# A change to a kernel

A Trainium2 kernel in raw Bass. Each change is traced through the code before it is run; then its result is given, and at the end why.

## The inputs

From the reference program:

~~~python
D_MODEL = 1024
BATCH = 1
SEQ = 512
DEPTH = 1
D_MIX = D_MODEL
C_CONV = D_MIX // 2
C_POOL = D_MIX - C_CONV
CONV_HEADS = 8
CONV_WIDTH = 31
POOL_WINDOWS = (2, 4, 8, 16)
N_POOL_GROUPS = len(POOL_WINDOWS)
POOL_GROUP = C_POOL // N_POOL_GROUPS
D_IN = 2 * C_CONV + C_POOL
D_FF = ((8 * D_MODEL // 3 + 255) // 256) * 256
RMS_EPS = 1e-6
LN_EPS = 1e-5
DEPTH_2 = 2
CHUNK = 64
Q_BLOCK = 128
N_A_LAYERS = DEPTH_2 // 2
N_B_LAYERS = DEPTH_2 - N_A_LAYERS
HEAD_DIM = 64
FOX_HEADS = D_MODEL // HEAD_DIM
DIFF_HEADS = D_MODEL // (2 * HEAD_DIM)
DIFF_V_DIM = 2 * HEAD_DIM
D_FF_2 = 2816
CONV_WIDTH_2 = 3
ROPE_THETA = 10000.0
RMS_EPS_2 = 1e-5
DN_ALPHA = (2 * DEPTH_2) ** 0.25
DN_BETA = (8 * DEPTH_2) ** -0.25
_drawn_inputs = setup_inputs
def setup_inputs(seed=0):
    out = dict(first_inputs(seed))
    for name, value in second_inputs(seed + 1).items():
        if name != "x":
            out[name + "_2"] = value
    return out
def setup_inputs(seed=0):
    import zlib
    import numpy as np
    out = dict(_drawn_inputs(seed))
    spreads = {}
    factors = {'b_in': 5.846, 'ln_b': 5.491, 'b_subln_g_2': 8.0, 'ffn_conv_b_2': 6.331}
    for name, (base, spread) in spreads.items():
        noise = np.random.default_rng([zlib.crc32(name.encode()), seed]).standard_normal(out[name].shape)
        drawn = base * np.exp(spread * noise) if base else spread * noise
        out[name] = __import__('jax').numpy.asarray(drawn.astype(out[name].dtype))
    for name, factor in factors.items():
        out[name] = (out[name] * factor).astype(out[name].dtype)
    return out
~~~

## The kernel

This version passes the check below. Parts that the changes do not touch are left out, as marked.

~~~python
from contextlib import ExitStack, contextmanager
import numpy as np
import concourse.bass as bass
from concourse import mybir
P = 128
S = 512
D = 1024
DT = D // P
QT = S // P
C_CONV = 512
CT = C_CONV // P
TAPS = 31
WINDOWS = (2, 4, 8, 16)
PAD = 16
# ... lines 15 to 17 left out
HEAD = 64
FOX_HEADS = D // HEAD
DIFF_HEADS = D // (2 * HEAD)
CHUNK = 64
RMS_EPS, LN_EPS, SUB_EPS = 1e-6, 1e-5, 1e-5
ALPHA = 4.0 ** 0.25
LAMBDA_INIT = 0.8 - 0.6 * float(np.exp(-0.3))
MASKED = -1.0e30
UNITS = DT
# ... lines 27 to 38 left out
SPLIT = 2
STAGES = {}
_item, _turn = 0, DT
for _name, _n, _t in (("in", 12, 12), ("out", 8, 8), ("gu0", 2 * FT, 2 * FT), ("down0", 8 * len(DOWN), 8),
                      ("qkv1", 4 * UNITS, 4 * UNITS), ("out1", 8, 8), ("gu1", 2 * FT, 2 * FT),
                      ("down1", 8 * len(DOWN), 8), ("qkv2", 4 * UNITS, 4 * UNITS), ("out2", 8, 8),
                      ("gu2", 2 * FT, 2 * FT), ("down2", 8 * len(DOWN), 8), ("back", 0, 8)):
# ... lines 46 to 51 stand in the diff
for _name, _n in (("g_mix", 8), ("b_in", 12), ("b_dw", 4), ("ln_g", 4), ("ln_b", 4), ("s_pool", 4),
                  ("g_ffn", 8), ("g_final", 8), ("ln_attn_g_2", 16), ("ln_attn_b_2", 16),
                  ("ln_ffn_g_2", 16), ("ln_ffn_b_2", 16), ("b_subln_g_2", 1)):
    ROWS0[_name] = (_row, _n)
    _row += _n
ROWS_OF = [_row, TAPS * CT, 2 * 44, 2 * 44, 2 * 44, 2 * 44]
class Nth:
    def __init__(self, base, it=0, per=0):
        if isinstance(it, int):
            base, it, per = base + it * per, 0, 0
        self.base, self.it, self.per = base, it, per
    def __add__(self, k):
        return Nth(self.base + k, self.it, self.per)
    def times(self, m, k=0):
        return Nth(self.base * m + k, self.it, self.per * m)
    def n(self, k=0):
        return self.base + k if isinstance(self.it, int) else self.it * self.per + (self.base + k)
    def slot(self, size):
        assert self.per % size == 0
        return self.base % size
    def round(self, size, k=0):
        if isinstance(self.it, int):
            return self.base // size + k
        assert self.per % size == 0
        return self.it * (self.per // size) + (self.base // size + k)
class Chain:
    def __init__(self, eng, sem):
        self.eng, self.sem, self.count, self.it, self.per = eng, sem, 0, None, 0
    def did(self, ins):
        ins.then_inc(self.sem, 1)
        self.count += 1
    def sync(self):
        if self.it is None:
            self.eng.wait_ge(self.sem, self.count)
        else:
            self.eng.wait_ge(self.sem, self.it * self.per + self.count)
    def link(self, ins):
        self.did(ins)
        self.sync()
# ... lines 91 to 98 left out
def two_blocks(nc, A, out):
    ctx = ExitStack()
    with ctx:
        def sb(name, shape, dt=F32, stack=None):
            return (stack or ctx).enter_context(nc.sbuf_tensor(name, shape, dt))
        def pb(name, dt=F32):
            return ctx.enter_context(nc.psum_tensor(name, [P, 512], dt))
        def sem(name):
            return ctx.enter_context(nc.semaphore(name))
        def sems(name, n):
            return [sem(f"{name}{i}") for i in range(n)]
        xres = sb("xres", [P, DT, S])
        XH = sb("XH", [P, DT, S], F32R)
        XL = sb("XL", [P, DT, S], F32R)
        raw = sb("raw", [P, RAW, DT, P])
        WH = sb("WH", [P, SPLIT, DT, P], F32R)
        WL = sb("WL", [P, SPLIT, DT, P], F32R)
        par = sb("par", [P, 6 * P])
        ident = sb("ident", [P, P])
# ... lines 118 to 121 left out
        small = sb("small", [P, 96])
        tmp = [work[:, 0, :], work[:, 1, :]]
        ssum, ssq, rstd, mean = (work[:, i, :] for i in (2, 3, 4, 5))
        first = ExitStack()
        xin = sb("xin", [P, QT, D], stack=first)
        prow = sb("prow", [P, 6, P], stack=first)
        upad = sb("upad", [P, CT, TAPS - 1 + S], stack=first)
        sig = sb("sig", [P, 2, S], stack=first)
        vconv = sb("vconv", [P, CT, S], stack=first)
        ppad = sb("ppad", [P, CT, PAD + S], stack=first)
        psums = sb("psums", [P, 2, PAD + S], stack=first)
# ... lines 133 to 138 stand in the diff
        ffn = ExitStack()
        HH = sb("HH", [P, FT, S], F32R, stack=ffn)
        HL = sb("HL", [P, FT, S], F32R, stack=ffn)
        act_g = sb("act_g", [P, 2, S], stack=ffn)
        hid = sb("hid", [P, 2, S], stack=ffn)
        ffn.close()
        att = ExitStack()
        QKH = sb("QKH", [P, 2, 2, S], F32R, stack=att)
        QKL = sb("QKL", [P, 2, 2, S], F32R, stack=att)
        VH = sb("VH", [P, 2, S], F32R, stack=att)
        VL = sb("VL", [P, 2, S], F32R, stack=att)
# ... lines 150 to 168 left out
        yout = sb("yout", [P, 2 * QT, S], stack=back)
        back.close()
        lam_row = [small[0:1, 40:42], small[0:1, 42:44], small[0:1, 44:45]]
        bank = [pb("bank0"), pb("bank1")]
        sc = [pb("score0"), pb("score1")]
# ... lines 174 to 179 stand in the diff
        rope_in = sem("rope_in")
        w_landed = sems("w_landed", RAW)
        first_map = sem("first_map")
        w_hi = sem("w_hi")
        w_lo = sem("w_lo")
        item_done = sem("item_done")
        bank_read = sems("bank_read", 2)
        consts = sem("consts")
        turned_x = sem("turned_x")
        turned_par = sem("turned_par")
        par_ok = sem("par_ok")
        dv = sem("dv")
        av = sem("av")
        gv = sem("gv")
        sum_tiles = sem("sum_tiles")
        stats_done = sem("stats_done")
        var_ready = sem("var_ready")
        rstd_ready = sem("rstd_ready")
        xn_ready = sem("xn_ready")
        x_hi = sem("x_hi")
        x_lo = sem("x_lo")
# ... lines 201 to 206 stand in the diff
        h_lo = sems("h_lo", 2)
        g_act = sem("g_act")
        ff_lin = sems("ff_lin", 2)
        gate_done = sem("gate_done")
# ... lines 211 to 233 left out
        y_turned = sem("y_turned")
        y_out = sem("y_out")
        slots = [*h_lo, *hid_ready, *ex, *pt_l, *o_read, qk_lo, sub_lo]
        def pcol(name, t):
# ... lines 238 to 243 stand in the diff
            return w.rearrange("(k p) n -> p k n", p=P)
        w_in, w_out0 = cols(A["w_in"][0]), cols(A["w_out"][0])
        w_gate, w_up = cols(A["w_gate"][0]), cols(A["w_up"][0])
        a_in, a_out = cols(A["a_w_in_2"][0]), cols(A["a_w_out_2"][0])
        kv_w, b_q, b_out = cols(A["kv_w_2"]), cols(A["b_w_q_2"][0]), cols(A["b_w_out_2"][0])
        ff_in = [cols(A["ffn_w_in_2"][i]) for i in range(2)]
        downs = [cols(A["w_down"][0])] + [cols(A["ffn_w_out_2"][i]) for i in range(2)]
# ... lines 251 to 264 left out
        def _(sp):
            def load(g, src, kt=DT):
                if not (isinstance(g.it, int) and g.base < RAW):
                    sp.wait_ge(w_lo, g.n(1 - RAW))
                sp.dma_start(raw[:, g.slot(RAW), 0:kt, 0:src.shape[2]], src).then_inc(w_landed[g.slot(RAW)], 16)
            def stage(name, times, per, source):
                with sp.Fori(0, times) as it:
                    for j in range(per):
                        load(Nth(STAGES[name][0] + j, it, per), *source(it, j))
# ... lines 274 to 284 stand in the diff
                return source
            def pairs(wa, wb, first_b=0):
                def source(it, j):
                    return ((wa, wb)[j % 2][:, :, bass.ds(it * 2 * P + (j // 2 + (first_b if j % 2 else 0)) * P, P)],)
# ... lines 289 to 297 left out
            sp.wait_ge(item_done, STAGES["qkv1"][0])
            sp.dma_start(wf[:, :, :], a_in[:, :, 3 * D:3 * D + FOX_HEADS]).then_inc(wf_in, 16)
            sp.dma_start(small[0:FOX_HEADS, 48:49], A["a_b_f_2"].rearrange("o h -> h o")).then_inc(wf_in, 16)
            def units(name, wq, wk, wv):
                with sp.Fori(0, UNITS) as it:
                    for j in range(4):
                        g = Nth(STAGES[name][0] + j, it, 4)
                        if j < 2 and name == "qkv2":
                            src = (wq, wk)[j]
                            sp.wait_ge(w_lo, g.n(1 - RAW))
                            sp.dma_start(raw[:, g.slot(RAW), :, 0:HEAD],
                                         src[:, :, bass.ds(it * HEAD, HEAD)]).then_inc(first_map, 16)
                            sp.wait_ge(first_map, it * 32 + 16 * (j + 1))
                            sp.dma_start(raw[:, g.slot(RAW), :, HEAD:P],
                                         src[:, :, bass.ds(it * HEAD + D // 2, HEAD)]).then_inc(w_landed[g.slot(RAW)], 16)
# ... lines 313 to 334 left out
        def _(pool):
            own = Chain(pool, gv)
            def low(g, kt=DT):
                pool.wait_ge(w_hi, g.n(1))
                s = g.slot(SPLIT)
                pool.tensor_tensor(WL[:, s, 0:kt, :], raw[:, g.slot(RAW), 0:kt, :], WH[:, s, 0:kt, :].bitcast(F32),
                                   ALU.subtract).then_inc(w_lo, 1)
            pool.memset(ident[:, :], 0.0).then_inc(consts, 1)
# ... lines 343 to 346 left out
            for c in range(CT):
                pool.memset(ppad[:, c, 0:PAD], 0.0).then_inc(consts, 1)
                pool.memset(upad[:, c, 0:TAPS - 1], 0.0).then_inc(consts, 1)
            for c in range(2):
                pool.memset(psums[:, c, 0:PAD], 0.0).then_inc(consts, 1)
# ... lines 352 to 359 left out
            pool.tensor_copy(identb[:, :], ident[:, :]).then_inc(consts, 1)
            for n, q in enumerate(slots):
                pool.memset(small[:, 64 + n:65 + n], 0.0).then_inc(q, OPEN)
            def lows_of_x(m, src):
                for t in range(DT):
                    pool.wait_ge(x_hi, DT * m + t + 1)
                    pool.tensor_tensor(XL[:, t, :], src(t), XH[:, t, :].bitcast(F32),
                                       ALU.subtract).then_inc(x_lo, 1)
# ... lines 368 to 378 stand in the diff
                    own.link(pool.tensor_tensor(dst[:, PAD:], src[:, PAD:], src[:, PAD - d:PAD + S - d], ALU.add))
                    src, d, side = dst, 2 * d, 1 - side
# ... lines 381 to 386 stand in the diff
                                   ALU.subtract).then_inc(pool_lo, 1)
            for c in range(CT):
                pool.wait_ge(cv_hi, c + 1)
                pool.tensor_tensor(XL[:, c, :], vconv[:, c, :], XH[:, c, :].bitcast(F32),
                                   ALU.subtract).then_inc(cv_lo, 1)
            def lows(name, times, per):
                with pool.Fori(0, times) as it:
                    for j, kt in enumerate(loop_with_sizes(name, per)):
                        low(Nth(STAGES[name][0] + j + 2, it, per), kt)
            def lows_of_hidden(name, layer):
                with pool.Fori(0, FT // 2) as it:
                    for j in range(2):
# ... lines 399 to 402 left out
                        pool.tensor_tensor(HL[:, bass.ds(it * 2 + j, 1), :], hid[:, j:j + 1, :],
                                           HH[:, bass.ds(it * 2 + j, 1), :].bitcast(F32), ALU.subtract).then_inc(h_lo[j], 1)
# ... lines 405 to 422 left out
            def unit_lows(iu, au):
                for j in range(4):
# ... lines 425 to 428 left out
                    if j < 2 and iu is not None:
                        pool.wait_ge(qk_hi, iu.times(2, 2 * UNITS + j).n(1))
                        pool.tensor_tensor(QKL[:, iu.slot(2), j, :], qk[:, :], QKH[:, iu.slot(2), j, :].bitcast(F32),
                                           ALU.subtract).then_inc(qk_lo, 1)
# ... lines 433 to 441 left out
        def _(pe):
            def product(out_, wh, wl, xh, xl, start, stop):
                pe.matmul(out_, wh, xl, start=start, stop=False)
                pe.matmul(out_, wh, xh, start=False, stop=False)
                return pe.matmul(out_, wl, xh, start=False, stop=stop)
            def step(g, b, hi, lo, k0, k, kt, start, stop):
                if k == 0:
                    pe.wait_ge(w_lo, g.n(1))
                s = g.slot(SPLIT)
                mm = product(bank[b][:, :], WH[:, s, k, :], WL[:, s, k, :], hi[:, k0 + k, :], lo[:, k0 + k, :],
                             start and k == 0, stop and k == kt - 1)
                if k == kt - 1:
                    mm.then_inc(item_done, 1)
            def item(g, b, hi, lo, k0, kt, start, stop):
                for k in range(kt):
# ... lines 457 to 477 stand in the diff
                    for j in range(4):
                        whole(name, j, it, x=x)
            def normed(m):
                return lambda k: pe.wait_ge(x_lo, DT * m + k + 1)
            def down(name, layer):
                for q in h_lo:
                    pe.wait_ge(q, (layer + 1) * FT // 2 + OPEN)
# ... lines 485 to 491 left out
            def stats(m, centred):
                pe.wait_ge(sum_tiles, DT * (m + 1))
                mm = pe.matmul(sc[0][:, :], ones[:, :], ssq, start=True, stop=True)
                if centred:
                    mm = pe.matmul(sc[1][:, :], ones[:, :], ssum, start=True, stop=True)
                mm.then_inc(stats_done, 1)
            pe.wait_ge(consts, 3)
            pe.wait_ge(x_in, 16 * QT)
            for t in range(DT):
                if t >= 2:
                    pe.wait_ge(bank_read[t % 2], t // 2)
# ... lines 503 to 518 stand in the diff
                    pe.wait_ge(pool_out, i - 1)
                pe.matmul(tb[i % 2][:, :], wpool[:, i, :], ypool[:, i, :], start=True, stop=True).then_inc(pool_mm, 1)
            pe.wait_ge(cv_sum, CT)
# ... lines 522 to 528 stand in the diff
            stats(2, False)
            pe.wait_ge(wf_in, 32)
            for k in range(DT):
                pe.wait_ge(xn_ready, 2 * DT + k + 1)
                mm = pe.matmul(sc[0][0:FOX_HEADS, :], wf[:, k, :], xres[:, k, :], start=(k == 0), stop=(k == DT - 1))
            mm.then_inc(gate_done, 1)
            def unit_steps(name, u, ready=None):
# ... lines 536 to 551 left out
            def turn_v(name, layer, u):
                pe.wait_ge(bank_read[0], u.times(4, STAGES[name][1] + 2).round(2, 1))
                bank_free(u.times(4, STAGES[name][1] + 3))
                for q in range(QT):
                    mm = pe.transpose(bank[1][:, q * P:(q + 1) * P], vt[:, q * P:(q + 1) * P], ident[:, :])
                mm.then_inc(v_turned, 1)
# ... lines 558 to 567 left out
            def turn_map(b, used, src, i):
                pe.wait_ge(pn[b], used.n(1))
                pe.wait_ge(pt_l[b], used.n() + OPEN)
                for j in range(i + 1):
                    mm = pe.transpose(tb[b][:, j * P:(j + 1) * P], src[:, j * P:(j + 1) * P], ident[:, :])
                mm.then_inc(t_done[b], 1)
            def attend(e, slot, turn):
                pe.wait_ge(o_read[e], turn.n() + OPEN)
                for j in range(QT):
                    mm = product(ob[e][:, j * P:], VH[:, slot, j * P:(j + 1) * P], VL[:, slot, j * P:(j + 1) * P],
# ... lines 578 to 596 left out
            def fox_slot(u):
                slot = u.slot(2)
                def work_of(sl):
                    if sl == 1:
                        turn_v("qkv1", 0, u)
                    if sl < 8:
# ... lines 603 to 606 left out
                        rows = slice(HEAD * (sl % 2), HEAD * (sl % 2) + HEAD)
# ... lines 608 to 617 left out
            def fox_part(iu, au):
                if au is None:
                    unit_steps_fed("qkv1", 2)
                elif iu is None:
                    def ready(k):
# ... lines 623 to 636 left out
            def diff_slot(u):
                slot = u.slot(2)
                first = 4 * UNITS
                def work_of(sl):
# ... lines 641 to 644 left out
                    if sl < 8:
                        if sl == 0:
                            pe.wait_ge(qk_lo, u.times(2, 2).n() + OPEN)
                        rows = slice(HEAD * (sl % 2), HEAD * (sl % 2) + HEAD)
# ... lines 649 to 661 left out
            def diff_part(iu, au):
                if au is None:
                    unit_steps_fed("qkv2", 4)
                    pe.wait_ge(lam_a, 1)
                    pe.matmul(tb[0][:, 0:1], ones[0:1, :], lam_row[2], start=True, stop=True).then_inc(lam_b, 1)
                    pe.wait_ge(lam_d, 1)
                elif iu is None:
                    def ready(k):
# ... lines 670 to 681 left out
            stats(6, True)
            pe.wait_ge(x_hi, 7 * DT)
            for n in range(2 * QT):
                u = Nth(STAGES["back"][1] + n)
                bank_free(u)
                for k in range(4):
                    mm = pe.transpose(bank[u.slot(2)][:, k * P:(k + 1) * P],
                                      xres[:, n % 2 * 4 + k, n // 2 * P:(n // 2 + 1) * P], ident[:, :])
                mm.then_inc(y_turned, 1)
# ... lines 691 to 713 stand in the diff
                    act.wait_ge(item_done, g.n(1 - SPLIT))
                act.activation(WH[:, g.slot(SPLIT), 0:kt, :], raw[:, g.slot(RAW), 0:kt, :], ACT.Copy).then_inc(w_hi, 1)
            def warm(func):
                act.activation(small[:, 90:91], small[:, 46:47], func)
            def root(m):
                act.wait_ge(var_ready, m + 1)
                act.activation(rstd, work[:, 1, :], ACT.Sqrt).then_inc(rstd_ready, 1)
            def norm_rms(m, src):
                root(m)
                for t in range(DT):
                    act.wait_ge(xn_ready, DT * m + t + 1)
                    act.activation(XH[:, t, :], src(t), ACT.Copy).then_inc(x_hi, 1)
            def norm_ln(m, g, b, split=True):
                root(m)
                for t in range(DT):
                    act.wait_ge(xn_ready, DT * m + t + 1)
                    y = act.activation(xres[:, t, :], tmp[t % 2], ACT.Identity, bias=b(t), scale=g(t))
                    if split:
                        own.link(y)
                        act.activation(XH[:, t, :], xres[:, t, :], ACT.Copy).then_inc(x_hi, 1)
                    else:
                        y.then_inc(x_hi, 1)
            def highs(name, times, per):
# ... lines 737 to 760 stand in the diff
                    act.wait_ge(pool_lo, i - 1)
                act.activation(mixp[:, i % 2, :], tb[i % 2][:, :], ACT.Copy, scale=pcol("s_pool", i)).then_inc(pool_out, 1)
                act.wait_ge(pool_out, i + 1)
                act.activation(XH[:, CT + i, :], mixp[:, i % 2, :], ACT.Copy).then_inc(pool_hi, 1)
            act.wait_ge(cv_var, 1)
            act.activation(rstd, work[:, 1, :], ACT.Sqrt).then_inc(cv_rstd, 1)
            for c in range(CT):
                act.wait_ge(cv_n, 2 + c)
                own.link(act.activation(vconv[:, c, :], vconv[:, c, :], ACT.Silu, bias=pcol("ln_b", c), scale=pcol("ln_g", c)))
                act.activation(XH[:, c, :], vconv[:, c, :], ACT.Copy).then_inc(cv_hi, 1)
            highs("out", 2, 4)
            norm_rms(1, lambda t: tmp[t % 2])
            def hidden_hi(it, j, layer, name):
                act.wait_ge(bank_read[1], Nth(STAGES[name][1] + 2 * j + 1, it, 4).round(2, 1))
                act.activation(HH[:, bass.ds(it * 2 + j, 1), :], hid[:, j:j + 1, :], ACT.Copy).then_inc(h_hi, 1)
            warm(ACT.Silu)
            with act.Fori(0, FT // 2) as it:
                for j in range(2):
                    g = Nth(STAGES["gu0"][0] + 2 * j, it, 4)
                    high(g + 2)
                    act.wait_ge(item_done, g.n(1))
                    act.wait_ge(bank_read[1], Nth(STAGES["gu0"][1] + 2 * j + 1, it, 4).round(2, -1))
                    act.activation(act_g[:, j, :], bank[0][:, :], ACT.Silu).then_inc(bank_read[0], 1)
# ... lines 784 to 788 left out
            act.activation(tmp[1][0:FOX_HEADS, :], tmp[1][0:FOX_HEADS, :], ACT.Exp).then_inc(gate_b, 1)
# ... lines 790 to 809 left out
            def fox_part(iu, au):
                for sl in range(13):
# ... lines 812 to 824 left out
                    if iu is not None and sl in SLOT_OF_ITEM:
                        j = SLOT_OF_ITEM.index(sl)
                        if j < 2:
                            act.wait_ge(item_done, iu.times(4, STAGES["qkv1"][0] + j + 1).n())
                            act.activation(QKH[:, iu.slot(2), j, :], bank[j][:, :], ACT.Copy,
                                           scale=1.0 if j else HEAD ** -0.5).then_inc(qk_hi, 1)
# ... lines 831 to 837 left out
            def conv_hidden(name, layer):
                warm(ACT.Silu)
                with act.Fori(0, FT // 2) as it:
                    for j in range(2):
                        g = Nth(STAGES[name][0] + 2 * j, it, 4)
                        for side, dst in ((0, act_g), (1, hid)):
# ... lines 844 to 850 left out
                            act.activation(dst[:, j, :], bank[side][:, :], ACT.Identity, bias=ff_par(layer - 1, 3, n),
                                           scale=ff_par(layer - 1, 2, n)).then_inc(ff_lin[side], 1)
# ... lines 853 to 868 left out
            def diff_part(iu, au):
                first = 4 * UNITS
                before = None if au is None or (isinstance(au.it, int) and au.base == 0) else au + -1
                for sl in range(13):
# ... lines 873 to 890 left out
                    if iu is not None:
# ... lines 892 to 897 left out
                        if sl in (4, 8):
                            j = sl // 4 - 1
                            act.wait_ge(item_done, iu.times(4, STAGES["qkv2"][0] + j + 1).n())
                            for r in range(4):
                                o = r + 1 - 2 * (r % 2)
                                act.activation(rot[32 * r:32 * r + 32, :], bank[j][32 * o:32 * o + 32, :], ACT.Copy).then_inc(rot_ready, 1)
# ... lines 904 to 920 left out
            warm(ACT.Sqrt)
            norm_ln(6, lambda t: pcol("ln_ffn_g_2", DT + t), lambda t: pcol("ln_ffn_b_2", DT + t), split=False)
        @block.vector
        def _(dve):
            own = Chain(dve, dv)
            def add_squares(x, count):
                own.link(dve.tensor_tensor(tmp[0], x, x, ALU.mult))
                dve.tensor_tensor(ssq, ssq, tmp[0], ALU.add).then_inc(*count)
# ... lines 929 to 948 stand in the diff
                    own.link(dve.tensor_tensor(tmp[0], mean, mean, ALU.mult))
                    own.link(dve.scalar_tensor_tensor(out=tmp[1], in0=sc[0][:, :], scalar=1.0 / width, in1=tmp[0],
                                                      op0=ALU.mult, op1=ALU.subtract))
                    own.link(dve.tensor_scalar(tmp[1], tmp[1], 0.0, eps, ALU.max, ALU.add))
                else:
                    own.link(dve.tensor_scalar(tmp[1], sc[0][:, :], 1.0 / width, eps, ALU.mult, ALU.add))
                dve.reciprocal(tmp[1], tmp[1]).then_inc(var, 1)
                clear_sums()
            def norm(m, scale, centred, in_place):
# ... lines 958 to 962 left out
                for t in range(DT):
# ... lines 964 to 968 left out
                    if centred:
                        own.link(dve.tensor_tensor(tmp[t % 2], xres[:, t, :], rstd, ALU.mult))
                        dve.tensor_tensor(tmp[t % 2], tmp[t % 2], mean, ALU.subtract).then_inc(xn_ready, 1)
                    else:
                        dst = xres[:, t, :] if in_place else tmp[t % 2]
                        dve.scalar_tensor_tensor(out=dst, in0=xres[:, t, :], scalar=pcol(scale, t), in1=rstd,
                                                 op0=ALU.mult, op1=ALU.mult).then_inc(xn_ready, 1)
# ... lines 976 to 998 stand in the diff
            own.link(dve.tensor_tensor(mean, mean, rstd, ALU.mult))
            for c in range(CT):
                own.link(dve.tensor_tensor(vconv[:, c, :], vconv[:, c, :], rstd, ALU.mult))
                dve.tensor_tensor(vconv[:, c, :], vconv[:, c, :], mean, ALU.subtract).then_inc(cv_n, 1)
            def residual(name, m, items_of_tile, factor, centred):
                per = (2 if centred else 1) * 2
                with own.loop(DT // 2, per) as it:
                    for j in range(2):
# ... lines 1007 to 1009 left out
                        dve.wait_ge(item_done, last.n(1))
                        dve.scalar_tensor_tensor(out=r, in0=r, scalar=factor, in1=bank[j][:, :].rearrange("p (a s) -> p a s", a=1),
                                                 op0=ALU.mult, op1=ALU.add).then_inc(bank_read[j], 1)
                        dve.wait_ge(bank_read[j], u.round(2, 1))
                        dve.wait_ge(sum_tiles, Nth(DT * m + j, it, 2).n())
# ... lines 1015 to 1017 left out
                        dve.tensor_tensor(ssq, ssq, tmp[0], ALU.add).then_inc(sum_tiles, 1)
            residual("out", 1, 1, 1.0, False)
            norm(1, "g_ffn", False, False)
            with dve.Fori(0, FT // 2) as it:
                for j in range(2):
                    g, u = Nth(STAGES["gu0"][0] + 2 * j + 1, it, 4), Nth(STAGES["gu0"][1] + 2 * j, it, 4)
                    dve.wait_ge(item_done, g.n(1))
                    dve.wait_ge(bank_read[0], u.round(2, 1))
# ... lines 1026 to 1141 left out
            def diff_part(iu, au):
                first = 4 * UNITS
                for sl in range(13):
                    if au is not None:
# ... lines 1146 to 1151 left out
                        if sl in (2, 4, 6, 8):
# ... lines 1153 to 1160 left out
                            dve.scalar_tensor_tensor(out=pmap[:, m, 0:k], in0=pmap[:, m, 0:k], scalar=small[:, 8 + m:9 + m],
                                                     in1=pmap[:, m + 1, 0:k], op0=ALU.mult, op1=ALU.subtract).then_inc(pn[i % 2], 1)
# ... lines 1163 to 1165 left out
                    if iu is not None and sl in (5, 9):
                        j = (sl - 5) // 4
                        scale = 1.0 if j else HEAD ** -0.5
                        dve.wait_ge(rot_ready, iu.times(8, 4 * j).n(4))
                        dve.wait_ge(qk_lo, iu.times(2, j).n() + OPEN)
                        dve.scalar_tensor_tensor(out=qk[:, :], in0=bank[j][:, :], scalar=scale, in1=rope[:, 0, :],
                                                 op0=ALU.mult, op1=ALU.mult).then_inc(bank_read[j], 1)
                        own.link(dve.scalar_tensor_tensor(out=rot[:, :], in0=rot[:, :], scalar=scale, in1=rope[:, 1, :],
                                                          op0=ALU.mult, op1=ALU.mult))
                        dve.wait_ge(bank_read[j], iu.times(4, STAGES["qkv2"][1] + j).round(2, 1))
                        dve.tensor_tensor(qk[:, :], qk[:, :], rot[:, :], ALU.add).then_inc(roped, 1)
# ... lines 1177 to 1185 left out
            conv_hidden("gu2", 2)
            residual("down2", 6, len(DOWN), ALPHA, True)
            norm(6, None, True, False)
            for n in range(2 * QT):
# ... lines 1190 to 1196 stand in the diff
    ang = (np.arange(S, dtype=np.float32)[None, :] * inv[:, None]).astype(np.float32)
    cos, sin = np.cos(ang).astype(np.float32), np.sin(ang).astype(np.float32)
    return np.stack([np.concatenate([cos, cos, cos, cos]), np.concatenate([-sin, sin, -sin, sin])])
NAMES = ["x", "g_mix", "w_in", "b_in", "w_dw", "b_dw", "ln_g", "ln_b", "w_pool", "s_pool", "w_out", "g_ffn",
         "w_gate", "w_up", "w_down", "g_final", "a_w_in_2", "a_b_f_2", "a_w_out_2", "kv_w_2", "b_w_q_2",
         "b_lambda_2", "b_subln_g_2", "b_w_out_2", "ffn_w_in_2", "ffn_conv_w_2", "ffn_conv_b_2",
# ... lines 1203 to 1215 left out
~~~

## The check

Each version is built for the chip and then run in the instruction-level simulator with its race detector on. The run must end, and the outputs must be finite and agree with the reference within bounds. A version can fail by a data race, a semaphore race, a deadlock, NaN or inf, wrong values, a read of memory that it has not written, or a refusal by the build. The simulator fills memory that was never written with NaN and refuses most reads of bytes that still belong to an earlier tile.

## Change 1, to the kernel above

~~~diff
--- before.py
+++ after.py
@@ -46,6 +46,10 @@
     STAGES[_name] = (_item, _turn)
     _item, _turn = _item + _n, _turn + _t
 ITEMS = _item
+IN_ORDER = [("gate", 0), ("value", 0), ("pool", 0), ("pool", 1), ("gate", 1), ("value", 1),
+            ("gate", 3), ("value", 3), ("gate", 2), ("value", 2), ("pool", 2), ("pool", 3)]
+PE_TILE = 3
+DIAG_CHUNK = 8
 SIZES = {"down0": 2 * DOWN, "down1": 2 * DOWN, "down2": 2 * DOWN}
 ROWS0 = {}
 _row = 0
@@ -133,6 +137,12 @@
         ypool = sb("ypool", [P, CT, S], stack=first)
         wpool = sb("wpool", [P, CT, P], stack=first)
         mixp = sb("mixp", [P, 2, S], stack=first)
+        tap_h = sb("tap_h", [P, TAPS], F32R, stack=first)
+        tap_l = sb("tap_l", [P, TAPS], stack=first)
+        dg_h = sb("dg_h", [P, TAPS, P], F32R, stack=first)
+        dg_l = sb("dg_l", [P, TAPS, P], F32R, stack=first)
+        u_h = sb("u_h", [P, TAPS - 1 + S], F32R, stack=first)
+        u_l = sb("u_l", [P, TAPS - 1 + S], F32R, stack=first)
         cnts = sb("cnts", [P, PAD], stack=first)
         icnt = sb("icnt", [P, PAD], stack=first)
         first.close()
@@ -174,6 +184,7 @@
         tb = [pb("turned0"), pb("turned1")]
         ob = [pb("attended0"), pb("attended1")]
         x_in = sem("x_in")
+        rows0_in = sem("rows0_in")
         par_in = sem("par_in")
         small_in = sem("small_in")
         wf_in = sem("wf_in")
@@ -201,6 +212,12 @@
         cv_sum = sem("cv_sum")
         cv_stats, cv_var, cv_rstd = sem("cv_stats"), sem("cv_var"), sem("cv_rstd")
         cv_n, cv_hi, cv_lo = sem("cv_n"), sem("cv_hi"), sem("cv_lo")
+        squared = sem("squared")
+        taps_split = sem("taps_split")
+        diag_h, diag_l = sem("diag_h"), sem("diag_l")
+        u_hi, u_lo = sem("u_hi"), sem("u_lo")
+        pe_conv = sem("pe_conv")
+        pe_conv_out = sem("pe_conv_out")
         ypool_ready, pool_mm = sem("ypool_ready"), sem("pool_mm")
         pool_out, pool_hi, pool_lo = sem("pool_out"), sem("pool_hi"), sem("pool_lo")
         h_hi = sem("h_hi")
@@ -238,6 +255,8 @@
             return par[:, ROWS0[name][0] + t:ROWS0[name][0] + t + 1]
         def tap(j, c):
             return par[:, P + j * CT + c:P + j * CT + c + 1]
+        def in_item(kind, c):
+            return IN_ORDER.index((kind, c))
         def ff_par(layer, what, n):
             return par[:, bass.ds(n + ((2 + 2 * layer + what // 2) * P + (what % 2) * 44), 1)]
         def cols(w):
@@ -274,11 +293,34 @@
             xv = A["x"][0].rearrange("(q p) d -> p q d", p=P)
             for q in range(QT):
                 sp.dma_start(xin[:, q, :], xv[:, q, :]).then_inc(x_in, 16)
-            for n in range(12):
-                c = CT + n // 2 if n < 8 and n % 2 == 0 else n // 2 if n < 8 else n
+            def load_in(n):
+                kind, c = IN_ORDER[n]
+                c += {"gate": CT, "value": 0, "pool": 2 * CT}[kind]
                 load(Nth(n), w_in[:, :, c * P:(c + 1) * P])
-                if n == 3:
-                    sp.dma_start(wpool[:, :, :], A["w_pool"][0].rearrange("i g h -> g i h")).then_inc(small_in, 16)
+            def rows(i, r, src, signal):
+                n = src.shape[0]
+                sp.dma_start(prow[r:r + n, i, :], src).then_inc(signal, 16)
+            load_in(0)
+            load_in(1)
+            for name, (r, n) in ROWS0.items():
+                src = A[name]
+                if len(src.shape) == 1:
+                    src = src.rearrange("(t p) -> t p", p=P)
+                else:
+                    src = src.rearrange("l (t p) -> (l t) p", p=P)
+                rows(0, r, src, rows0_in)
+            load_in(2)
+            load_in(3)
+            rows(1, 0, A["w_dw"][0].rearrange("j (c p) -> (j c) p", p=P), par_in)
+            for layer in range(2):
+                taps = A["ffn_conv_w_2"][layer].rearrange("j (c p) -> j c p", p=P)
+                rows(2 + 2 * layer, 0, taps[0], par_in)
+                rows(2 + 2 * layer, 44, taps[1], par_in)
+                rows(3 + 2 * layer, 0, taps[2], par_in)
+                rows(3 + 2 * layer, 44, A["ffn_conv_b_2"][layer].rearrange("(c p) -> c p", p=P), par_in)
+            sp.dma_start(wpool[:, :, :], A["w_pool"][0].rearrange("i g h -> g i h")).then_inc(small_in, 16)
+            for n in range(4, 12):
+                load_in(n)
             def tiles(w, first=0):
                 def source(it, j):
                     return (w[:, :, bass.ds(it * 4 * P + (first + j) * P, P)],)
@@ -368,11 +410,10 @@
             low(Nth(0))
             low(Nth(1))
             lows_of_x(0, lambda t: tmp[t % 2])
-            for n in range(12):
-                low(Nth(n + 2))
-            pool.wait_ge(cv_n, 1)
-            for i, w in enumerate(WINDOWS):
-                pool.wait_ge(bank_read[i % 2], (DT + 8 + i) // 2 + 1)
+            def pooled(i):
+                w = WINDOWS[i]
+                n = in_item("pool", i)
+                pool.wait_ge(bank_read[n % 2], (DT + n) // 2 + 1)
                 src, d, side = ppad[:, i, :], 1, 0
                 while d < w:
                     dst = psums[:, side, :]
@@ -381,6 +422,24 @@
                 own.did(pool.tensor_tensor(ypool[:, i, 0:w], src[:, PAD:PAD + w], icnt[:, 0:w], ALU.mult))
                 own.link(pool.tensor_scalar(ypool[:, i, w:], src[:, PAD + w:], 1.0 / w, None, ALU.mult))
                 pool.tensor_tensor(ypool[:, i, :], ypool[:, i, :], ppad[:, i, PAD:], ALU.subtract).then_inc(ypool_ready, 1)
+            for n in range(12):
+                low(Nth(n + 2))
+                if n == 2:
+                    pool.wait_ge(taps_split, 2)
+                    for a in range(0, TAPS, DIAG_CHUNK):
+                        k = min(DIAG_CHUNK, TAPS - a)
+                        pool.tensor_tensor(dg_l[:, a:a + k, :], ident[:, :].unsqueeze(1).broadcast_to([P, k, P]),
+                                           tap_l[:, a:a + k].unsqueeze(2).broadcast_to([P, k, P]), ALU.mult).then_inc(diag_l, 1)
+                    pool.wait_ge(cv_n, 1)
+                if n == 5:
+                    pooled(0)
+                if n == 7:
+                    pooled(1)
+                if n == 10:
+                    pool.wait_ge(u_hi, 1)
+                    pool.tensor_tensor(u_l[:, :], upad[:, PE_TILE, :], u_h[:, :].bitcast(F32), ALU.subtract).then_inc(u_lo, 1)
+            pooled(2)
+            pooled(3)
             for i in range(CT):
                 pool.wait_ge(pool_hi, i + 1)
                 pool.tensor_tensor(XL[:, CT + i, :], mixp[:, i % 2, :], XH[:, CT + i, :].bitcast(F32),
@@ -457,21 +516,26 @@
                     step(g, b, hi, lo, k0, k, kt, start, stop)
             def bank_free(u):
                 pe.wait_ge(bank_read[u.slot(2)], u.round(2))
-            def two_items(name, ready):
+            def two_items(name, ready, order=tuple(range(DT))):
                 g, u = STAGES[name]
-                for k in range(DT):
+                for k in order:
                     ready(k)
                     for j in range(2):
-                        if k == 0:
+                        if k == order[0]:
                             bank_free(Nth(u + j))
-                        step(Nth(g + j), (u + j) % 2, XH, XL, 0, k, DT, True, True)
+                            pe.wait_ge(w_lo, g + j + 1)
+                        s = (g + j) % SPLIT
+                        mm = product(bank[(u + j) % 2][:, :], WH[:, s, k, :], WL[:, s, k, :], XH[:, k, :], XL[:, k, :],
+                                     k == order[0], k == order[-1])
+                        if k == order[-1]:
+                            mm.then_inc(item_done, 1)
             def whole(name, j, it=0, per=4, x=(XH, XL)):
                 u = Nth(STAGES[name][1] + j, it, per)
                 bank_free(u)
                 item(Nth(STAGES[name][0] + j, it, per), u.slot(2), *x, 0, DT, True, True)
-            def stage(name, times, ready=None, x=(XH, XL)):
+            def stage(name, times, ready=None, x=(XH, XL), order=tuple(range(DT))):
                 if ready:
-                    two_items(name, ready)
+                    two_items(name, ready, order)
                 for j in range(2, 4):
                     whole(name, j, x=x)
                 with pe.Fori(1, times) as it:
@@ -503,16 +567,27 @@
                 for q in range(QT):
                     mm = pe.transpose(bank[t % 2][:, q * P:(q + 1) * P], xin[:, q, t * P:(t + 1) * P], ident[:, :])
                 mm.then_inc(turned_x, 1)
-            pe.wait_ge(par_in, 16 * PAR_LOADS)
-            for i, n in enumerate(ROWS_OF):
-                mm = pe.transpose(tb[i // 4][:, i % 4 * P:i % 4 * P + n], prow[0:n, i, :], ident[0:n, 0:n])
+            def turn_rows(i):
+                n = ROWS_OF[i]
+                return pe.transpose(tb[i // 4][:, i % 4 * P:i % 4 * P + n], prow[0:n, i, :], ident[0:n, 0:n])
+            pe.wait_ge(rows0_in, 16 * len(ROWS0))
+            turn_rows(0).then_inc(turned_par, 1)
+            stats(0, False)
+            pe.wait_ge(par_in, 16 * TAP_LOADS)
+            for i in range(1, len(ROWS_OF)):
+                mm = turn_rows(i)
             mm.then_inc(turned_par, 1)
-            stats(0, False)
             two_items("in", normed(0))
             for n in range(2, 12):
                 whole("in", n)
+            pe.wait_ge(u_lo, 1)
+            pe.wait_ge(diag_h, TAPS)
+            pe.wait_ge(diag_l, -(-TAPS // DIAG_CHUNK))
+            for j in range(TAPS):
+                mm = product(ob[0][:, :], dg_h[:, j, :], dg_l[:, j, :], u_h[:, j:j + S], u_l[:, j:j + S], j == 0, j == TAPS - 1)
+            mm.then_inc(pe_conv, 1)
             pe.wait_ge(small_in, 16)
-            pe.wait_ge(par_ok, 2)
+            pe.wait_ge(par_ok, 1)
             for i in range(CT):
                 pe.wait_ge(ypool_ready, i + 1)
                 if i >= 2:
@@ -522,7 +597,8 @@
             pe.matmul(sc[0][:, :], ones[:, :], ssq, start=True, stop=True)
             pe.matmul(sc[1][:, :], ones[:, :], ssum, start=True, stop=True).then_inc(cv_stats, 1)
             pe.wait_ge(pool_lo, CT)
-            stage("out", 2, lambda k: pe.wait_ge(cv_lo, min(k + 1, CT)))
+            stage("out", 2, lambda k: pe.wait_ge(cv_lo, k + 1) if k < CT else None,
+                  order=(*range(CT, DT), *range(CT)))
             stats(1, False)
             stage("gu0", FT // 2, normed(1))
             down("down0", 0)
@@ -691,23 +767,6 @@
         @block.scalar
         def _(act):
             own = Chain(act, av)
-            def rows(i, r, src):
-                n = src.shape[0]
-                act.dma_start(prow[r:r + n, i, :], src).then_inc(par_in, 16)
-            for name, (r, n) in ROWS0.items():
-                src = A[name]
-                if len(src.shape) == 1:
-                    src = src.rearrange("(t p) -> t p", p=P)
-                else:
-                    src = src.rearrange("l (t p) -> (l t) p", p=P)
-                rows(0, r, src)
-            rows(1, 0, A["w_dw"][0].rearrange("j (c p) -> (j c) p", p=P))
-            for layer in range(2):
-                taps = A["ffn_conv_w_2"][layer].rearrange("j (c p) -> j c p", p=P)
-                rows(2 + 2 * layer, 0, taps[0])
-                rows(2 + 2 * layer, 44, taps[1])
-                rows(3 + 2 * layer, 0, taps[2])
-                rows(3 + 2 * layer, 44, A["ffn_conv_b_2"][layer].rearrange("(c p) -> c p", p=P))
             def high(g, kt=DT):
                 act.wait_ge(w_landed[g.slot(RAW)], g.round(RAW, 1) * 16)
                 if not (isinstance(g.it, int) and g.base < SPLIT):
@@ -737,24 +796,42 @@
                 with act.Fori(0, times) as it:
                     for j, kt in enumerate(loop_with_sizes(name, per)):
                         high(Nth(STAGES[name][0] + j + 2, it, per), kt)
-            high(Nth(0))
-            high(Nth(1))
+            for t in range(DT):
+                act.wait_ge(bank_read[t % 2], t // 2 + 1)
+                if t >= 2:
+                    act.wait_ge(sum_tiles, t - 1)
+                act.activation(tmp[t % 2], xres[:, t, :], ACT.Square).then_inc(squared, 1)
+                if t in (2, 5):
+                    high(Nth(t // 4))
+            warm(ACT.Sqrt)
             norm_rms(0, lambda t: tmp[t % 2])
-            act.wait_ge(par_ok, 2)
-            for n in range(12):
+            act.wait_ge(par_ok, 1)
+            gates = 0
+            for n, (kind, c) in enumerate(IN_ORDER):
                 high(Nth(n + 2))
                 u = Nth(STAGES["in"][1] + n)
-                if n < 8 and n % 2 == 0:
-                    c = n // 2
+                if kind == "gate":
                     act.wait_ge(item_done, n + 1)
-                    if c >= 2:
-                        act.wait_ge(bank_read[1], (DT + 2 * (c - 2) + 1) // 2 + 1)
-                    act.activation(sig[:, c % 2, :], bank[0][:, :], ACT.Sigmoid, bias=pcol("b_in", CT + c)).then_inc(bank_read[0], 1)
-                elif n >= 8:
+                    if gates >= 2:
+                        used = [i for i, x in enumerate(IN_ORDER) if x[0] == "value"][gates - 2]
+                        act.wait_ge(bank_read[1], (DT + used) // 2 + 1)
+                    act.activation(sig[:, gates % 2, :], bank[0][:, :], ACT.Sigmoid, bias=pcol("b_in", CT + c)).then_inc(bank_read[0], 1)
+                    gates += 1
+                elif kind == "pool":
                     act.wait_ge(item_done, n + 1)
                     act.wait_ge(consts, CONSTS)
-                    act.activation(ppad[:, n - 8, PAD:], bank[u.slot(2)][:, :], ACT.Identity,
-                                   bias=pcol("b_in", n)).then_inc(bank_read[u.slot(2)], 1)
+                    act.activation(ppad[:, c, PAD:], bank[u.slot(2)][:, :], ACT.Identity,
+                                   bias=pcol("b_in", 2 * CT + c)).then_inc(bank_read[u.slot(2)], 1)
+                if n == 4:
+                    act.wait_ge(taps_split, 2)
+                    for j in range(TAPS):
+                        act.activation(dg_h[:, j, :], ident[:, :], ACT.Copy,
+                                       scale=tap_h[:, j:j + 1].bitcast(F32)).then_inc(diag_h, 1)
+                if n == 10:
+                    act.wait_ge(bank_read[1], (DT + in_item("value", PE_TILE)) // 2 + 1)
+                    act.activation(u_h[:, :], upad[:, PE_TILE, :], ACT.Copy).then_inc(u_hi, 1)
+            act.wait_ge(pe_conv, 1)
+            act.activation(vconv[:, PE_TILE, :], ob[0][:, :], ACT.Identity, bias=pcol("b_dw", PE_TILE)).then_inc(pe_conv_out, 1)
             for i in range(CT):
                 act.wait_ge(pool_mm, i + 1)
                 if i >= 2:
@@ -929,20 +1006,25 @@
             def clear_sums():
                 own.did(dve.memset(ssum, 0.0))
                 own.link(dve.memset(ssq, 0.0))
+            own.did(dve.memset(small[:, 46:47], SUB_EPS))
             clear_sums()
-            for t in range(DT):
-                dve.wait_ge(turned_x, t + 1)
-                dve.tensor_copy(xres[:, t, :], bank[t % 2][:, :]).then_inc(bank_read[t % 2], 1)
-                dve.wait_ge(bank_read[t % 2], t // 2 + 1)
+            for t in range(DT + 1):
+                if t < DT:
+                    dve.wait_ge(turned_x, t + 1)
+                    dve.tensor_copy(xres[:, t, :], bank[t % 2][:, :]).then_inc(bank_read[t % 2], 1)
                 if t:
-                    dve.wait_ge(sum_tiles, t)
-                add_squares(xres[:, t, :], (sum_tiles, 1))
+                    dve.wait_ge(squared, t)
+                    if t > 1:
+                        dve.wait_ge(sum_tiles, t - 1)
+                    dve.tensor_tensor(ssq, ssq, tmp[(t - 1) % 2], ALU.add).then_inc(sum_tiles, 1)
+            def rows_out(i):
+                n = ROWS_OF[i]
+                own.did(dve.tensor_copy(par[:, i * P:i * P + n], tb[i // 4][:, i % 4 * P:i % 4 * P + n]))
+            dve.wait_ge(bank_read[0], DT // 2)
+            dve.wait_ge(bank_read[1], DT // 2)
             dve.wait_ge(turned_par, 1)
-            for i, n in enumerate(ROWS_OF):
-                own.did(dve.tensor_copy(par[:, i * P:i * P + n], tb[i // 4][:, i % 4 * P:i % 4 * P + n]))
+            rows_out(0)
             own.sync()
-            dve.memset(small[:, 46:47], SUB_EPS).then_inc(par_ok, 1)
-            dve.tensor_scalar(small[:, 47:48], pcol("b_subln_g_2", 0), 1.0 - LAMBDA_INIT, None, ALU.mult).then_inc(par_ok, 1)
             def moments(centred, var, width, eps):
                 if centred:
                     own.link(dve.tensor_scalar(mean, sc[1][:, :], 1.0 / width, None, ALU.mult))
@@ -976,23 +1058,48 @@
             def counted(per):
                 return lambda first, times: own.loop(times, per)
             norm(0, "g_mix", False, False)
+            dve.wait_ge(turned_par, 2)
+            for i in range(1, len(ROWS_OF)):
+                rows_out(i)
+            own.sync()
+            dve.tensor_scalar(small[:, 47:48], pcol("b_subln_g_2", 0), 1.0 - LAMBDA_INIT, None, ALU.mult).then_inc(par_ok, 1)
+            own.link(dve.tensor_copy(tap_h[:, :], par[:, P + PE_TILE:P + PE_TILE + TAPS * CT:CT]))
+            dve.tensor_tensor(tap_l[:, :], par[:, P + PE_TILE:P + PE_TILE + TAPS * CT:CT], tap_h[:, :].bitcast(F32),
+                              ALU.subtract).then_inc(taps_split, 2)
             dve.wait_ge(consts, CONSTS)
             dve.reciprocal(icnt[:, :], cnts[:, :]).then_inc(cv_n, 1)
-            for c in range(CT):
-                n = 2 * c + 1
+            def gated(c):
+                n = in_item("value", c)
+                k = [x[1] for x in IN_ORDER if x[0] == "gate"].index(c)
                 dve.wait_ge(item_done, n + 1)
-                dve.wait_ge(bank_read[0], (DT + 2 * c) // 2 + 1)
+                dve.wait_ge(bank_read[0], (DT + n - 1) // 2 + 1)
                 dve.scalar_tensor_tensor(out=upad[:, c, TAPS - 1:], in0=bank[1][:, :], scalar=pcol("b_in", c),
-                                         in1=sig[:, c % 2, :], op0=ALU.add, op1=ALU.mult).then_inc(bank_read[1], 1)
-                dve.wait_ge(bank_read[1], (DT + 2 * c + 1) // 2 + 1)
-                own.link(dve.tensor_scalar(vconv[:, c, :], upad[:, c, 0:S], tap(0, c), pcol("b_dw", c), ALU.mult, ALU.add))
-                for j in range(1, TAPS):
+                                         in1=sig[:, k % 2, :], op0=ALU.add, op1=ALU.mult).then_inc(bank_read[1], 1)
+                dve.wait_ge(bank_read[1], (DT + n) // 2 + 1)
+            def taps(c, a, b):
+                if a == 0:
+                    own.link(dve.tensor_scalar(vconv[:, c, :], upad[:, c, 0:S], tap(0, c), pcol("b_dw", c), ALU.mult, ALU.add))
+                for j in range(max(a, 1), b):
                     own.link(dve.scalar_tensor_tensor(out=vconv[:, c, :], in0=upad[:, c, j:j + S], scalar=tap(j, c),
                                                       in1=vconv[:, c, :], op0=ALU.mult, op1=ALU.add))
-                if c:
-                    dve.wait_ge(cv_sum, c)
+            def add_conv(c, k):
+                if k:
+                    dve.wait_ge(cv_sum, k)
                 own.did(dve.tensor_tensor(ssum, ssum, vconv[:, c, :], ALU.add))
                 add_squares(vconv[:, c, :], (cv_sum, 1))
+            gated(0)
+            taps(0, 0, TAPS)
+            add_conv(0, 0)
+            gated(1)
+            taps(1, 0, TAPS // 2)
+            gated(PE_TILE)
+            taps(1, TAPS // 2, TAPS)
+            add_conv(1, 1)
+            gated(2)
+            taps(2, 0, TAPS)
+            add_conv(2, 2)
+            dve.wait_ge(pe_conv_out, 1)
+            add_conv(PE_TILE, 3)
             dve.wait_ge(cv_stats, 1)
             moments(True, cv_var, C_CONV, LN_EPS)
             dve.wait_ge(cv_rstd, 1)
@@ -1190,7 +1297,7 @@
                 u = Nth(STAGES["back"][1] + n)
                 dve.wait_ge(y_turned, n + 1)
                 dve.tensor_copy(yout[:, n, :], bank[u.slot(2)][:, :]).then_inc(bank_read[u.slot(2)], 1)
-PAR_LOADS = len(ROWS0) + 1 + 8
+TAP_LOADS = 1 + 8
 CONSTS = 3 + 2 * CT + 2 + PAD + 1 + 3
 def rope_tables():
     inv = (1.0 / (np.float32(10000.0) ** (np.arange(0, HEAD, 2, dtype=np.float32) / np.float32(HEAD)))).astype(np.float32)
~~~

### Trace

1. Hunks in order.
- H1: `IN_ORDER`, `PE_TILE = 3`, `DIAG_CHUNK = 8`.
- H2: new SBUF `tap_h`, `tap_l`, `dg_h`, `dg_l`, `u_h`, `u_l` in `first`.
- H3, H4: new semaphores.
- H5: `in_item`.
- H6 (sp): `w_in` in the new order; the `prow` loads move from act, on `rows0_in` and `par_in`.
- H7, H8 (pool): `pooled`, `dg_l`, `u_l`.
- H9 (pe): `order` in `two_items`.
- H10 (pe): `turn_rows` split, `ob[0]` convolution, `par_ok` 1.
- H11 (pe): "out" runs k = 4..7, 0..3.
- H12 (act): DMAs removed.
- H13 (act): squares, gates, `dg_h`, `u_h`, `vconv[:, 3]`.
- H14, H15 (dve): square sums, `rows_out`, tap split, reordered convolution.
- H16: `TAP_LOADS = 9`.

2. Space. Per partition `dg_h` and `dg_l` take 2·31·128·4 = 31744 B, `u_h` and `u_l` 4336 B, taps 248 B: about 35.5 KiB more. The printed base is xres, XH, XL 48 KiB, WH and WL 16 KiB, `par` 3 KiB; the printed part of `first` was about 62 KiB. `HH`/`HL` depend on `FT`, which is left out. `RAW` and `work` are also left out, so the total cannot be formed.

3. DMA counts. `rows0_in`: 13 entries, wait 208. `par_in`: 1 + 2·4 = 9 loads, wait 144. Both are full counts. `load(Nth(4))` may wait on `w_lo`, but every `prow` load and `wpool` is issued before it. Loads 0..3 were issued unconditionally before too; `w_lo` 1 and 2 come from `low(0)`, `low(1)`, which need only `high(0)` (t = 2, `2 // 4 = 0`) and `high(1)` (t = 5). Those depend on the transposes of x alone. If `RAW` is 2, `load_in(2)` waits `w_lo` 1 and `load_in(3)` `w_lo` 2, both reachable.

4. Squares. Act at t waits `bank_read[t % 2] >= t // 2 + 1`, the copy into `xres[:, t]`. For t = 2 it waits `sum_tiles >= 1`, the add that read `tmp[0]`. For t = 7 it waits 6, the add of tile 5 in `tmp[1]`. Dve at t copies tile t, then waits `squared >= t` and adds tile t−1. Eight increments meet `stats(0)`'s wait of 8. `moments` rewrites `tmp[1]` after dve's adds, which waited `squared` up to 8; the wait before it in `norm` is left out.

5. PSUM collision question: act reads only `xres` in the square loop, not the bank. `tb[0]`: `turn_rows(0)` writes columns 0..; dve reads after `turned_par >= 1`. Pe then writes rows 1..3 into `tb[0]` columns 128.. after `stats(0)` and `par_in`. Is that ordered after dve's `rows_out(0)` read of the same bank? Pe waits `sum_tiles >= 8` in `stats(0)`. Dve's last add increments `sum_tiles` to 8 **before** `dve.wait_ge(turned_par, 1)` and `rows_out(0)`. So pe's chain is: `turn_rows(0)`, wait `sum_tiles` 8, matmul into `sc[0]`, wait `par_in` 144, `turn_rows(1)` into `tb[0][:, 128:252]`. Dve's chain is: add 8, waits on `bank_read`, wait `turned_par` 1, copy `tb[0][:, 0:ROWS_OF[0]]`. No dve increment after that copy is waited on by pe before `turn_rows(1..3)`: `own.did` raises `dv`, which only dve waits on. The earlier pe waits (`bank_read` up to 3) come from copies that precede it. The two accesses are unordered.

6. Do they share bank and quadrant? `tb[0]` is `[P, 512]` fp32, one 2 KiB bank. The transpose of `prow[0:n, i, :]` ([n, 128]) gives 128 partitions × n columns, so all four quadrants. Dve reads all 128 partitions. `ROWS_OF[0]` = 8+12+4·4+8+8+64+1 = 117, so the bytes are disjoint (columns 0..116 against 128..). The Trainium skill, page "PSUM — Partial Sum Buffer", states that two engines on one bank × quadrant collide even at disjoint columns, with error status and wrong read data, and that guarding must be by bank, not address. Before the change all six transposes finished before `turned_par >= 1` let dve read; the split removes that order. This is a bank conflict that nothing orders: pe becomes free for `turn_rows(1)` right after the eighth add, the same moment dve starts its copy.

7. Second read: `rows_out(1..5)` follows `turned_par >= 2`, set on the last transpose; matmuls complete in program order. The pool matmuls into `tb` come after `par_ok >= 1`, raised after `own.sync()` over those copies. Ordered.

8. `warm(ACT.Sqrt)` reads `small[:, 46:47]`. Dve's memset is covered by `clear_sums`' `own.link`, then by `bank_read` increments that act waited on. Written first.

9. Banks of "in": turn u = 8 + n, bank n % 2. Gates sit at n = 0, 4, 6, 8 (bank 0), values at 1, 5, 7, 9 (bank 1), pools at 2, 3, 10, 11. Counts after item n: `(8 + n) // 2 + 1`. `gated(0)` waits `bank_read[0] >= 5`, `gated(1)` 7, `gated(3)` 8, `gated(2)` 9. `sig` slots: k = 0, 1, 2, 3 give 0, 1, 0, 1 on both sides. Gate 2 waits `bank_read[1] >= 5` (value 0), gate 3 waits 7 (value 1). Increments of `bank_read[1]` alternate dve and act, but `bank_free` puts each item after the previous read, so values are unambiguous. `pooled(0)` waits `bank_read[0] >= 6`, `pooled(1)` `bank_read[1] >= 6`, `pooled(2)` 10, `pooled(3)` 10. Correct.

10. Deadlock test. Pool at n = 2 waits `taps_split` and `cv_n`; dve reaches them after `norm(0)` and `turned_par` 2, both before item 0. `xn_ready` and `x_lo` interplay precedes the loop. Act at n = 4 waits the same. Pool n = 10 waits `u_hi`; act reaches it after `high(12)`, which waits `item_done >= 11`, needing `w_lo` 11 (pool n = 8) and `bank_read[0] >= 9`. Item 11 needs `bank_read[1] >= 9`, `gated(2)`, which dve reaches without pe convolution. `low(13)` waits `high(13)`, needing item 11 done. No cycle.

11. Taps. The slice starts at 131, step 4, stop 255: 31 columns, P + 4j + 3 = `tap(j, 3)`. `taps_split` is raised by 2 once and waited at 2; `tap_h` is linked first. `diag_l` gets 4 increments (8, 8, 8, 7), `diag_h` 31. `product` gives diag(h)·(xl + xh) + diag(l)·xh over `u[:, j:j+S]`, matching the dve form; bias added on act. `u_h` waits `bank_read[1] >= 8` (n = 7), and the padding follows `consts`, waited at n = 2. The broadcast operands on pool with float32r output are new; the Trainium skill does not say whether the builder accepts them.

12. Sums: `add_conv` waits `cv_sum` 1, 2, 3; tile 3 follows `pe_conv_out`. "out": k = 4..7 follow `pool_lo >= 4`, k = 0..3 wait `cv_lo`; start at k = 4, stop at k = 3; `w_lo` waited at the first k. `XH[:, CT + i]` writes follow `pe_conv`, after all "in" items.

13. Weighing. Counts and indices agree and no cycle appears. The one unordered pair is dve's `rows_out(0)` read of `tb[0]` against pe's `turn_rows(1..3)` writes into the same bank, on every schedule lacking a semaphore edge. Its bytes are disjoint, so it shows only if the detector works by bank, which the list of failures includes. A refusal for space or the broadcast operands cannot be formed from printed lines. The forecast is a PSUM bank race.

Verdict before the run: it fails with a data race (chance of passing: 40 in 100).

### Result

The version failed with a data race.

~~~text
PsumBankConflict: PSUM bank conflict (core 0): PE WRITE(turned0) and the earlier DVE READ(turned0) both use PSUM bank 4, partitions 0-31, and nothing orders them: the earlier instruction is DVE instruction #20 and engine PE is only synchronized with DVE instructions through #19.
Prior Instruction I-7220 : DVE TensorCopy wait:S[turned_par]>=1 out=[dt.float32@par_set:[[768, 128], [1, 117]]] in=[dt.float32@turned0_set:[[512, 128], [1, 117]]]  update:S[dv]++1
Current Instruction I-1479 :  PE Matmult wait:S[par_in]>=144 out=[dt.float32@turned0_set+128:[[512, 128], [1, 124]]] in=[dt.float32@ident_set:[[128, 124], [1, 124]], dt.float32@prow_set+128:[[768, 124], [1, 128]]] start_tensor_calc=True stop_tensor_calc=True is_transpose=True tile_size=(128, 128) tile_position=(0, 0) 
~~~

## Trying a fix

Step 5 of the trace found this pair, and step 6 its shared bank. The message's DVE instruction #20 is `rows_out(0)`, reading 117 columns of `turned0`; the PE write at offset 128, 124 columns wide, is `turn_rows(1)`. PE knows DVE only through #19. A repair must put a DVE signal later than that copy before `turn_rows(1)`.

~~~diff
--- before.py
+++ after.py
@@ -575,4 +575,5 @@
             stats(0, False)
             pe.wait_ge(par_in, 16 * TAP_LOADS)
+            pe.wait_ge(xn_ready, 1)
             for i in range(1, len(ROWS_OF)):
                 mm = turn_rows(i)
~~~

The first `xn_ready` increment comes from `norm(0, ...)`, after `rows_out(0)` and `own.sync()`, so the read of `turned0` precedes `turn_rows(1)`. The normalization needs `stats(0, False)`, issued earlier, and ScalarE's root, not the later transposes; no cycle shows in the printed lines. `turned1` has no such early read. Later `xn_ready` increments follow the counted one. Space is unchanged. The main risk is a second fault in the reordered convolution, or a left-out wait in `norm`. Chance of passing: 84 in 100.

The patched version passed the check.

The run confirms that the added order removes the conflict and that no later fault was hidden; no chip ran it. The patch adds more order than needed: PE also waits for the moments, ScalarE's root and the first normalized tile. The forecast's risk in `norm` concerned left-out lines. "A repair must put a DVE signal" is false: a separate bank for row group 0 would also do.

## Why change 1 failed

The deciding rule comes from the Trainium skill, "PSUM — Partial Sum Buffer": two engines on one bank × quadrant collide even at disjoint columns. Before the change `turned_par` was raised once, on the last of the six transposes, so every write preceded every read. A chip would be harmed when the two overlap: an error status, and possibly wrong data read into `par` (not run).

The trace in hindsight. Steps 5 and 6 decided it, and their finding holds. Step 6's phrase "right after the eighth add" is too strong, because PE also issues the `stats(0, False)` matmul and waits for `par_in` 144, as step 5 lists.

Step 3's "Those depend on the transposes of x alone" is false: `high(0)` and `high(1)` also wait on `w_landed` for their own weight loads, and act waits on `sum_tiles` before them. SP issues those two loads before `load_in(2)`, so its conclusion stands.

Step 10 reaches the right conclusion. `bank_free` for u = 19 waits 19 // 2 = 9, and `gated(2)` (n = 9) raises the count to (8 + 9) // 2 + 1 = 9. Its words "both before item 0" also hold, in the patched version too: PE issues the transpose that raises `turned_par` to 2 before `two_items("in", normed(0))`. Item 0 cannot finish until `x_lo` reaches 8, which needs all eight `xn_ready` increments of `norm(0)`. One phrase in it is false: "Act at n = 4 waits the same", because of these two semaphores act waits there on `taps_split` only, not on `cv_n`.

Step 9's "alternate dve and act" is false: for items 1, 3, 5, 7, 9, 11 the increments of `bank_read[1]` come from dve, act, dve, dve, dve, act. Its conclusion rests on `bank_free` and stands.

Step 2 has a wrong sum. The printed tiles of `first` before the change come to 67552 B per partition, about 66 KiB and not 62.

Steps 2, 3 and 4 rested on left-out lines (`RAW`, `FT`, `norm`). The build accepted the space and the broadcast operands, and the detector reports a conflict by bank and 32 partitions ("PSUM bank 4, partitions 0-31") even where the columns are disjoint, which settles step 13's doubts. Step 13's words "which the list of failures includes" were unsupported, because the list names a data race and does not mention banks.

To carry over. When a batch of PE writes into one PSUM tensor is split so that another engine reads the first part early, check that the later writes either wait on that read, or go to another bank or to other 32-partition quadrants. Disjoint columns in the same bank and quadrant give no protection.
